# A change to a kernel

A Trainium2 kernel in raw Bass. Each change is traced through the code before it is run; then its result is given, and at the end why.

## The inputs

From the reference program:

~~~python
D_MODEL = 1024
BATCH = 1
SEQ = 256
DEPTH = 1
PLE_DIM = 256
EPS = 1e-6
LRU_WIDTH = 1024
LRU_BLOCKS = 8
LRU_BLOCK = LRU_WIDTH // LRU_BLOCKS
LRU_CONV = 4
LRU_C = 8.0
N_HEADS = 8
HEAD_DIM = 128
N_KV_HEADS = 2
GROUP = N_HEADS // N_KV_HEADS
ATTN_WIDTH = N_HEADS * HEAD_DIM
KV_WIDTH = N_KV_HEADS * HEAD_DIM
IDX_HEADS = 8
IDX_DIM = 64
TOPK_MAX = 256
Q_BLOCK = 128
N_BUCKETS = 32
MAX_DISTANCE = 128
D_FF = 3072
FFN_CONV = 3
IN_SPLITS = (LRU_WIDTH, LRU_WIDTH, ATTN_WIDTH, KV_WIDTH, KV_WIDTH,
             IDX_HEADS * IDX_DIM, IDX_DIM, IDX_HEADS, D_MODEL, D_MODEL)
IN_WIDTH = sum(IN_SPLITS)
CHUNK = 64
LEFT_CHUNKS = 8
BAND = (LEFT_CHUNKS + 1) * CHUNK
NEG = -1e30
A_HEADS = 8
A_HEAD_DIM = 64
A_WIDTH = A_HEADS * A_HEAD_DIM
REL_CLIP = 128
B_HEADS = 4
B_HEAD_DIM = 64
B_V_DIM = 2 * B_HEAD_DIM
B_QK_WIDTH = B_HEADS * 2 * B_HEAD_DIM
B_WIDTH = B_HEADS * B_V_DIM
T5_BUCKETS = 32
T5_MAX_DIST = 128
N_BRANCH = 2
D_FF_2 = 2816
_drawn_inputs = setup_inputs
def setup_inputs(seed=0):
    out = dict(first_inputs(seed))
    for name, value in second_inputs(seed + 1).items():
        if name != "x":
            out[name + "_2"] = value
    return out
def setup_inputs(seed=0):
    import zlib
    import numpy as np
    out = dict(_drawn_inputs(seed))
    spreads = {}
    factors = {'lru_conv_b': 3.221,
     'lru_ba': 64.0,
     'lru_bx': 40.198,
     'q_norm': 7.33,
     'k_norm': 8.0,
     'ffn_conv_b': 8.0,
     'ple_norm': 6.156,
     'ffn1_norm_2': 3.158,
     'b_gate_2': 8.0,
     'rel_bias_a_2': 22.392,
     'lambda_q2_2': 45.432,
     'lambda_k2_2': 200.0,
     'subln_g_2': 3.654,
     'ffn2_norm_2': 3.857,
     'lambda_k1_2': 2.898}
    for name, (base, spread) in spreads.items():
        noise = np.random.default_rng([zlib.crc32(name.encode()), seed]).standard_normal(out[name].shape)
        drawn = base * np.exp(spread * noise) if base else spread * noise
        out[name] = __import__('jax').numpy.asarray(drawn.astype(out[name].dtype))
    for name, factor in factors.items():
        out[name] = (out[name] * factor).astype(out[name].dtype)
    return out
~~~

## The kernel

This version passes the check below. Parts that the changes do not touch are left out, as marked.

~~~python
import math
from contextlib import ExitStack
import numpy as np
import concourse.bass as bass
from concourse import mybir
F32 = mybir.dt.float32
F32R = mybir.dt.float32r
ACT = mybir.ActivationFunctionType
ALU = mybir.AluOpType
AX = mybir.AxisListType.X
P = 128
T = 256
D = 1024
# ... lines 14 to 19 left out
H1, H2 = F1 // P, F2 // P
RING = 3
SLOT = 2048
# ... lines 23 to 50 left out
READ_BY = {e: [0] for e in "AD"}
# ... lines 52 to 71 left out
def slot(u):
    j = down_index(u)
    return u % RING if j is None else (u - j + j // 2) % RING
# ... lines 75 to 147 left out
    both = np.where(rel > 0, 16, 0) + np.where(n < 8, n, np.minimum(large, 15))
    buckets = np.arange(32)[:, None]
    return np.concatenate([buckets == causal[None], buckets == both[None]], axis=1).astype(f)
def build(nc, A, onehots, out):
    with ExitStack() as ctx:
# ... lines 153 to 157 left out
        wh = sb("wh", [P, RING, SLOT], F32R)
        wl = sb("wl", [P, RING, SLOT], F32R)
# ... lines 160 to 177 left out
        ident = sb("ident", [P, P])
# ... lines 179 to 190 left out
        scrap = sb("scrap", [P, 1])
        rms = sb("rms", [P, 2])
        hrms = sb("hrms", [P, 8])
        qinv = sb("qinv", [P, 16])
        msq = sb("msq", [P, 2, 2])
        kgain = sb("kgain", [P, 1])
        table = sb("table", [8, 2, REL])
        psum = ctx.enter_context(nc.psum_tensor("psum", [P, 8, 512], F32))
        banks = [psum[:, i, :] for i in range(8)]
        score_bank = banks[3:5]
# ... lines 201 to 208 stand in the diff
        xtok = page_x[:, :, :].rearrange("p k t -> p (k t)").rearrange("p (i d) -> p i d", i=2)
        by_tokens = lambda page: page[:, :, :].rearrange("p k t -> p (k t)").rearrange("p (i d) -> p i d", i=2)
        residual = by_tokens(page_y)
        final_gain = bias8[:, 0:4, :].rearrange("p k t -> p (k t)")
        final_squares = by_tokens(page_q)
        conv, gate_b = page_x, page_x
        lgate, prod = page_g, page_g
        squares = page_y
        v1 = vals[:, 0:512]
        qidx = vals[:, 512:1536].rearrange("p (m t) -> p m t", m=4)
# ... lines 219 to 244 left out
        mm_done = sem("mm_done")
        read_a, read_d = sem("read_a"), sem("read_d")
# ... lines 247 to 287 left out
        residual_turned, residual_copied, final_gain_loaded = sem("residual_turned"), sem("residual_copied"), sem("final_gain_loaded")
        final_added, final_gained, final_sq, final_bias_ready = (
            sem("final_added"), sem("final_gained"), sem("final_sq"), sem("final_bias_ready"))
        final_root, final_inverse = sem("final_root"), sem("final_inverse")
        fin_copied, fin_copied_d, stored = sem("fin_copied"), sem("fin_copied_d"), sem("stored")
        block = ctx.enter_context(nc.Block())
        def group(u):
            return FIRST_GROUP[u]
# ... lines 296 to 334 left out
        def _(sp):
            xin = A["x"][0].rearrange("(i p) d -> p i d", p=P)
            for h in range(2):
                for i in range(2):
                    sp.dma_start(xtok[:, i, h * 512:(h + 1) * 512], xin[:, i, h * 512:(h + 1) * 512]).then_inc(x_loaded[h], 16)
# ... lines 340 to 351 left out
            def cols(name, c0, n=256):
# ... lines 353 to 466 left out
            for j in range(12):
                def pieces(slot, j=j):
                    k0, nk = final_tiles(j)
# ... lines 470 to 491 left out
        def o_view(t):
            if t < 12:
                i, heads = HEAD_GROUPS[t % 6]
                part = slice(0, P)
# ... lines 496 to 499 left out
            else:
                i, heads = DIFF_TILES[t - 12]
                part, tiles = slice(0, P), slice(4 + heads[0], 4 + heads[-1] + 1)
# ... lines 503 to 508 left out
        def _(act):
# ... lines 510 to 532 left out
            def norm_high(n):
                for k in range(K):
                    act.wait_ge(xn_done, K * WRITTEN[n] + k + 1)
                    high, _, t0 = normed(n)
# ... lines 537 to 543 left out
            def gained_high(k0, nk):
                for k in range(k0, k0 + nk):
                    act.wait_ge(x_turned, k // 2 + 1)
                    act.activation(hh[:, 16 + k, :], turned_x[k // 2][:, (k % 2) * T:(k % 2 + 1) * T], ACT.Copy,
                                   scale=param("mix_norm", k)).then_inc(ux_high, 1)
# ... lines 549 to 607 left out
            def exps(a):
# ... lines 609 to 611 left out
                for n in range(len(heads)):
                    part = logit[:, a % 4, n * w:(n + 1) * w]
# ... lines 614 to 622 left out
            def o_high(t):
                part, tiles, tok, src = o_view(t)
# ... lines 625 to 629 left out
            def first_tap(m):
                g = group(U[f"LX{m}"])
                group_done(g)
                for s in range(2):
                    n = 2 * m + s
                    act.activation(conv[:, n, :], bank(g)[:, s * T:(s + 1) * T], ACT.Identity, bias=param("lru_conv_b", n),
                                   scale=param("lru_conv_w", 24 + n)).then_inc(tap_done, 1)
# ... lines 637 to 704 left out
            def lru_tanhs(b, blocks):
# ... lines 706 to 708 left out
                for n in blocks:
# ... lines 710 to 712 left out
                    act.activation(li[:, n, :], bank(g)[:, T:2 * T], ACT.Tanh, bias=param("lru_bx", 4 * b + n),
                                   scale=0.5).then_inc(read_a, 1)
            def lru_exps(b, between=None):
                act.wait_ge(read_a, READ_BY["A"][group(U[f"RI{b}"]) + 4])
                lr = lru_r[b]
                for n in range(4):
                    c = cvec[:, 2, 4 * b + n:4 * b + n + 1]
                    act.activation(decay[:, n, :], lr[:, n, :], ACT.Exp, bias=c, scale=c).then_inc(lru_exp, 1)
# ... lines 721 to 723 left out
                for n in range(4):
                    c = cvec[:, 2, 4 * b + n:4 * b + n + 1]
                    act.activation(lr[:, n, :], lr[:, n, :], ACT.Tanh, bias=c, scale=c).then_inc(lru_exp, 1)
                act.activation(lsq[:, :, :], decay, ACT.Square).then_inc(lru_sq, 1)
            def lru_root(b):
                act.wait_ge(lru_m2, b + 1)
                act.activation(lru_r[b], lru_r[b], ACT.Sqrt, scale=-0.25).then_inc(lru_mult, 1)
            def y_high(b):
                act.wait_ge(lru_y, b + 1)
                act.activation(hh[:, 8 + 4 * b:12 + 4 * b, :], lru_i[b], ACT.Copy).then_inc(yh_done, 1)
# ... lines 734 to 740 left out
            for m in range(4):
# ... lines 742 to 754 left out
                elif m == 1:
                    act.wait_ge(read_a, READ_BY["A"][group(U["LG3"]) + 1])
# ... lines 757 to 764 left out
            for m in range(4):
# ... lines 766 to 770 left out
                act.activation(gate_b[:, 2 * m:2 * m + 2, :], gate_b[:, 2 * m:2 * m + 2, :], ACT.Tanh, scale=0.5)
# ... lines 772 to 774 left out
            for n in range(8):
                if n:
                    round_unit(U["YB"] + n + 2)
                if n < 7:
# ... lines 779 to 781 left out
                    act.activation(logit[:, n % 4, :].rearrange("p (a t) -> p a t", a=2), low_part(BRANCH_BASE[n]),
                                   ACT.Copy).then_inc(branch_low, 1)
            def merged_high(n, page):
                high = (xh, hh[:, 8:16, :])[n]
                for m in range(4):
                    act.wait_ge(merged_done, 4 * n + m + 1)
                    act.activation(high[:, 2 * m:2 * m + 2, :], page[:, 2 * m:2 * m + 2, :], ACT.Copy).then_inc(xh_done, 1)
            def unscaled_high(n, k0, nk):
                for k in range(k0, k0 + nk):
                    high, _, t0 = unscaled(n)
                    act.activation(high[:, t0 + k, :], x[:, k, :], ACT.Copy, scale=param(NORMS[n], k)).then_inc(ux_high, 1)
# ... lines 793 to 801 left out
            def out_squares(name, n):
                preload(ACT.Sqrt)
                for m in range(4):
                    round_unit(U[name] + m + 2)
                    if m < 3:
                        square_x(read_d, READ_BY["D"][group(U[name] + m) + 1], 2 * m, 2)
                        unscaled_high(n, 2 * m, 2)
                last_tiles(n, last_add, 1 if name == "WO" else 2, read_d, READ_BY["D"][group(U[name] + 3) + 1])
            merged_high(0, page_q)
            out_squares("WO", 1)
            round_unit(U["UP1"] + 2)
            rms_root(1)
            copy_inv(1)
# ... lines 815 to 821 stand in the diff
                    u, j = U[name] + r, r % 3
                    group_done(group(u), i)
                    act.activation(page_q[:, 2 * j:2 * j + 2, :], low_part(RING_BASE[j]), ACT.Copy).then_inc(low_copied, 1)
                def summed(r, i):
                    act.wait_ge(scaled, SCALED_BEFORE[n] + r + 1 + 3 * i)
                def activate(r, i=0):
                    j = r % 3
                    if conv_too:
                        act.wait_ge(taps, 2 * (r + 1) + 6 * i)
                        src = logit[:, j, 0:T]
                    else:
# ... lines 833 to 835 left out
                def first_tap_of(r, i=0):
# ... lines 837 to 839 left out
                    act.activation(logit[:, j, 0:T], page_x[:, 2 * j, :], ACT.Identity,
                                   bias=param("ffn_conv_b", row), scale=param("ffn_conv_w", row + 48)).then_inc(last_tap, 1)
# ... lines 842 to 861 left out
            def ffn_down(name, n):
                def square(c):
# ... lines 864 to 866 left out
                    act.wait_ge(read_d, READ_BY["D"][group(U[name]) + 3 * c + 3])
                    if n in UNSCALED:
                        act.activation(xh[:, c:c + 1, :], xc, ACT.Copy, scale=param(NORMS[n], c)).then_inc(ux_high, 1)
                    act.activation(squares[:, at:at + 1, :], xc, ACT.Square).then_inc(sq_done, 1)
# ... lines 871 to 908 left out
            def gate_tanh(e):
                h = half_number(e, 0)
                act.wait_ge(half_added, h + 2)
                act.activation(gate_tile(h), gate_tile(h), ACT.Tanh, bias=param("b_gate_2", h - 8), scale=0.5)
                act.activation(gate_tile(h + 1), gate_tile(h + 1), ACT.Tanh, bias=param("b_gate_2", h - 7), scale=0.5).then_inc(read_a, 1)
            va_in, vb_in = (v.rearrange("p (i d) -> p i d", i=2) for v in (va, vb))
            for e in range(20):
# ... lines 916 to 920 left out
                ps = bank(g)
# ... lines 922 to 927 left out
                elif e in (5, 11):
                    group_done(g)
                    for i in range(2):
                        act.activation((va_in if e < 6 else vb_in)[:, i, :], bank(g - 1 + i)[:, :], ACT.Copy).then_inc(read_a, 1)
# ... lines 932 to 939 left out
                elif t >= 12:
# ... lines 941 to 943 left out
                    act.activation(ob_raw(t, True), o_bank[:, 0:w], ACT.Square).then_inc(hsq, 1)
                    act.activation(ob_raw(t), o_bank[:, 0:w], ACT.Copy).then_inc(ob_copied, 1)
                if "S" in MIX2[e]:
                    exps(MIX2[e]["S"])
                    exps(MIX2[e]["S"] + 1)
# ... lines 949 to 956 left out
            merged_high(1, page_g)
            out_squares("WO2", 5)
            round_unit(U["UP3"] + 2)
            rms_root(5)
            copy_inv(5)
            ffn_up("UP3", ACT.Silu, H2, 5)
            u = U["FD"]
            for j in range(3, 8):
                round_unit(u + j)
                if j == 3:
# ... lines 967 to 975 stand in the diff
                round_unit(u + j)
            act.wait_ge(final_bias_ready, 1)
            o = out[0].rearrange("(i p) d -> p i d", p=P)
            for i in range(2):
                final_square(1, i)
# ... lines 981 to 986 stand in the diff
        @block.gpsimd
        def _(pool):
            pool.memset(ones[:, :], 1.0).then_inc(consts, 1)
            pool.memset(ident[:, :], 0.0).then_inc(pool_seq, 1)
            pool.memset(eps[:, :], EPS).then_inc(consts, 1)
            pool.memset(clip_table, 0.0).then_inc(consts, 1)
            pool.wait_ge(pool_seq, 1)
            pool.affine_select(out=ident[:, :], in_=ident[:, :], compare_op=ALU.not_equal, fill=1.0, base=0,
                               pattern=[[-1, P]], channel_multiplier=1).then_inc(consts, 1)
            def split_norm(n, name):
                for k in range(POOL_LOWS[n]):
                    pool.wait_ge(xh_done, HI[name] + k + 1)
                    high, low, t0 = normed(n)
                    pool.tensor_tensor(low[:, t0 + k, :], squares[:, k, :], high[:, t0 + k, :].bitcast(F32), ALU.subtract).then_inc(lo_done, 1)
# ... lines 1001 to 1012 left out
            def split(high, low, src):
                pool.tensor_copy(high, src).then_inc(hi_done, 1)
                seq[0] += 1
                pool.wait_ge(hi_done, seq[0])
                pool.tensor_tensor(low, src, high.bitcast(F32), ALU.subtract).then_inc(lo_done, 1)
# ... lines 1018 to 1023 left out
            def split_merged(name, page, high, low):
                for m in range(4):
                    pool.wait_ge(xh_done, HI[name] + m + 1)
                    pool.tensor_tensor(low[:, 2 * m:2 * m + 2, :], page[:, 2 * m:2 * m + 2, :],
                                       high[:, 2 * m:2 * m + 2, :].bitcast(F32), ALU.subtract).then_inc(lo_done, 1)
            def split_hidden(name, n_hidden, prods):
                base = seq[0]
                def one(r, i):
                    j = r + 3 * i if isinstance(i, int) else None
                    pool.wait_ge(prod_done, prods + r + 1 + 3 * i)
                    at = bass.ds(i * 3 + r + HIDDEN[name], 1) if j is None else slice(j + HIDDEN[name], j + HIDDEN[name] + 1)
                    high, low = parts[:, at, 0, :], parts[:, at, 1, :]
                    src = prod[:, r % 3:r % 3 + 1, :]
                    pool.tensor_copy(high, src).then_inc(hi_done, 1)
                    pool.wait_ge(hi_done, base + r + 1 + 3 * i)
                    pool.tensor_tensor(low, src, high.bitcast(F32), ALU.subtract).then_inc(lo_done, 1)
# ... lines 1040 to 1045 left out
            def add_squares(n, tiles):
                for j, (k, event) in enumerate(tiles):
                    pool.wait_ge(sq_done, SQ[n] + event)
                    if n > 1 or j:
                        pool.wait_ge(added, ADDED[n] + j)
                    pool.tensor_tensor(squares[:, 0, :], squares[:, 0, :], squares[:, k, :], ALU.add).then_inc(added, 1)
            def add_squares_down(n):
                with pool.Fori(0, 3) as c2:
                    for r in range(2):
                        pool.wait_ge(sq_done, SQ[n] + 2 + r + c2 * 2)
                        pool.wait_ge(added, ADDED[n] + r + c2 * 2)
                        pool.tensor_tensor(squares[:, 0, :], squares[:, 0, :], squares[:, 1 + r, :], ALU.add).then_inc(added, 1)
# ... lines 1058 to 1063 left out
            pool.wait_ge(mm_done, group(U["PR"]) - 2)
# ... lines 1065 to 1074 left out
        def _(dve):
            seq = [0]
            def mark(ins):
                ins.then_inc(dve_seq, 1)
                seq[0] += 1
                return seq[0]
            def need(n):
                dve.wait_ge(dve_seq, n)
            def rest_unit(u, i3=0):
                dve.wait_ge(rounded, u + 1 + 3 * i3)
                dve.tensor_tensor(place(wl, u), place(raw, u), place(wh, u).bitcast(F32), ALU.subtract).then_inc(rest, 1)
            def rest_half(u, s, signal, event, value):
                dve.wait_ge(event, value)
                part = [t[:, u % RING, :].rearrange("p (k n) -> p k n", n=256)[:, :, s * P:(s + 1) * P] for t in (wl, raw, wh)]
                dve.tensor_tensor(part[0], part[1], part[2].bitcast(F32), ALU.subtract).then_inc(signal, 1)
            def norm_inverse(n):
                dve.wait_ge(root_done, n + 1)
                dve.reciprocal(rms[:, :], rms[:, :]).then_inc(inv_ready, 1)
            def norm_tiles(n):
# ... lines 1094 to 1102 left out
                for k in range(POOL_LOWS[n], K):
                    dve.wait_ge(xh_done, HI[f"N{n}"] + k + 1)
                    high, low, t0 = normed(n)
                    dve.tensor_tensor(low[:, t0 + k, :], squares[:, k, :], high[:, t0 + k, :].bitcast(F32), ALU.subtract).then_inc(late_lows, 1)
# ... lines 1107 to 1109 left out
            def unscaled_low(n, k0, nk):
                high, low, t0 = unscaled(n)
                for k in range(k0, k0 + nk):
                    dve.wait_ge(ux_high, 8 * UNSCALED[n] + k + 1)
                    dve.scalar_tensor_tensor(out=low[:, t0 + k, :], in0=x[:, k, :], scalar=param(NORMS[n], k),
                                             in1=high[:, t0 + k, :].bitcast(F32), op0=ALU.mult, op1=ALU.subtract).then_inc(ux_low, 1)
# ... lines 1116 to 1281 left out
            def o_low(t):
                part, tiles, tok, src = o_view(t)
# ... lines 1284 to 1286 left out
            def conv_rest(m):
                dve.wait_ge(conv_high, m + 1)
                part = slice(2 * m, 2 * m + 2)
# ... lines 1290 to 1390 left out
            def gated(name, m, page, ps=None):
                g = group(U[name]) + m
                ps = bank(g) if ps is None else ps
                dve.wait_ge(mm_done, g + 1)
                part = page[:, 2 * m:2 * m + 2, :].rearrange("p a t -> p (a t)")
                dve.scalar_tensor_tensor(out=part, in0=part, scalar=1.0, in1=ps[:, :], op0=ALU.add,
                                         op1=ALU.mult).then_inc(read_d, 1)
            def gated_sum(n, page):
# ... lines 1399 to 1404 left out
                part = page[:, 2 * m:2 * m + 2, :].rearrange("p a t -> p (a t)")
# ... lines 1406 to 1422 left out
            def add_out(name, n):
                for m in range(4):
                    u = U[name] + m
                    dve.wait_ge(mm_done, group(u) + 1)
                    if m < 3:
                        part = x[:, 2 * m:2 * m + 2, :]
# ... lines 1429 to 1434 left out
                    else:
                        for s, signal in ((0, last_add), (1, read_d)):
                            part = x[:, 6 + s, :]
# ... lines 1438 to 1441 left out
            def ffn_up(name, n_hidden, acts, lows, with_conv, n):
# ... lines 1443 to 1447 left out
                def scale_unit(r, i):
                    j = r % 3
                    if with_conv:
                        dve.wait_ge(read_d, READ_BY["D"][group(U[name]) + r + 1] + 3 * i)
                        dve.wait_ge(inv_copied, UNSCALED[n] + 1)
                        for half_of, signal in ((0, scaled), (1, value_scaled)):
                            part = page_x[:, 2 * j + half_of, :]
# ... lines 1455 to 1499 left out
            def ffn_down(name, scale, n=None):
                g = group(U[name])
                downs = ("DN1", "DN2").index(name)
                def add(c):
                    xc = x[:, c:c + 1, :]
                    dve.wait_ge(mm_done, g + chunk_done(name, c))
                    main, low = main_part(down_base(name, c), 1), low_part(down_base(name, c), 1)
                    first = dve.scalar_tensor_tensor(out=xc, in0=main, scalar=scale, in1=xc, op0=ALU.mult, op1=ALU.add)
                    if c == 7:
                        first.then_inc(read_d, 1)
# ... lines 1510 to 1512 left out
                    dve.scalar_tensor_tensor(out=xc, in0=low, scalar=scale, in1=xc, op0=ALU.mult, op1=ALU.add).then_inc(read_d, 1)
# ... lines 1514 to 1530 left out
            for m in range(4):
                part, pr = page_x[:, 2 * m:2 * m + 2, :], page_g[:, 2 * m:2 * m + 2, :]
                for n, (a, b) in enumerate(((0, 2),) if m < 3 else ((0, 1), (1, 2))):
                    if m == 3 and n == 0:
                        dve.wait_ge(gate_half, 1)
                    else:
                        dve.wait_ge(read_a, READ_BY["A"][group(U["PG"] + m) + 1])
                    at = 2 * (m + n)
                    dve.tensor_tensor(part[:, a:b], part[:, a:b], pr[:, a:b], ALU.mult).then_inc(ple_mul, 1)
                    dve.wait_ge(ple_mul, at + 1)
                    xp = x[:, 2 * m + a:2 * m + b, :]
                    dve.tensor_tensor(xp, xp, part[:, a:b], ALU.add).then_inc(ple_mul, 1)
# ... lines 1543 to 1549 left out
            for e in range(3):
                g = group(U["QA"]) + e
                dve.wait_ge(mm_done, g + 1)
# ... lines 1553 to 1559 left out
                ins.then_inc(read_d, 1)
# ... lines 1561 to 1563 left out
            for e in range(20):
# ... lines 1565 to 1568 left out
                if e in HALVED:
                    for s in range(2):
# ... lines 1571 to 1573 left out
                        else:
                            dve.wait_ge(mm_done, group(U["QA"]) + e + 1)
                        dst = by_half(gate_tile(h)) if e < 8 else gate_tile(h)
                        dve.tensor_reduce(dst, both_parts(gate_bank(h), e < 8), AX, ALU.add).then_inc(half_added, 1)
# ... lines 1578 to 1589 left out
            dve.wait_ge(read_a, READ_BY["A"][group(U["BA"])])
# ... lines 1591 to 1596 left out
                    for t in (12, 13, 14):
                        o_low(t)
                name, page = (("BA", page_g), ("BB", page_x))[e // 2]
                for m in (2 * (e % 2), 2 * (e % 2) + 1):
                    gated(name, m, page)
                    if e >= 2:
                        merge(m, page_g, "BB")
                if e == 1:
                    rest_unit(U["BA"] + e + 2)
            add_out("WO2", 5)
# ... lines 1607 to 1637 stand in the diff
            def three(ps, slot, w0, high, low, first, last):
                w = wh[:, slot, w0:w0 + P]
                mm(ps, w, high, start=first, stop=False)
                mm(ps, w, low, start=False, stop=False)
                return mm(ps, wl[:, slot, w0:w0 + P], high, start=False, stop=last)
            def split_product(ps, slot, w0, both, first, last):
                w = wh[:, slot, w0:w0 + P]
                mm(ps, w, both.rearrange("p h t -> p (h t)"), start=first, stop=False)
                return mm(ps[:, 0:T], wl[:, slot, w0:w0 + P], both[:, 0, :], start=False, stop=last)
            def split_half(u, s, base, both, t0=0, before=None, ks=range(K)):
                for k in ks:
                    if before:
                        before(k)
                    ins = split_product(banks[base + s], u % RING, k * 256 + s * P, both[:, t0 + k, :, :], k == 0, k == K - 1)
                return ins
            def both_halves(u, base, both, t0=0, ks=range(K), before=None):
                for k in ks:
                    if before:
                        before(k)
                    for s in range(2):
                        w = k * 256 + s * P
                        mm(banks[base + s], wh[:, u % RING, w:w + P], both[:, t0 + k, :, :].rearrange("p h t -> p (h t)"),
                           start=(k == 0), stop=False)
                for k in ks:
                    for s in range(2):
                        w = k * 256 + s * P
                        ins = mm(banks[base + s][:, 0:T], wl[:, u % RING, w:w + P], both[:, t0 + k, 0, :],
                                 start=False, stop=(k == K - 1))
                return ins
            def split_pair(u, base, i3=0, both=xx, t0=0):
                unit_ready(u, i3)
                both_halves(u, base, both, t0).then_inc(mm_done, 1)
            def bank_free(g):
                if g in (group(U["PR"]), group(U["PR"]) + 1, group(U["PR"]) + 2):
                    pe.wait_ge(read_d, READ_BY["D"][group(U["DN1"])])
                elif group(U["QA"]) <= g < group(U["QA"]) + 3:
                    pe.wait_ge(read_d, READ_BY["D"][(group(U["UP2"]) + 3, group(U["DN2"]) + 21, group(U["DN2"]) + 24)[g - group(U["QA"])]])
# ... lines 1675 to 1678 left out
                elif g >= 3 and LAST_READER[g - 3] != "-":
                    e = LAST_READER[g - 3]
                    pe.wait_ge(read_a if e == "A" else read_d, READ_BY[e][g - 2])
            def unit_ready(u, i3=0):
                pe.wait_ge(rest, u + 1 + 3 * i3)
            def half_pair(u, s, passes=(0, 1, 2), before=None, high=xh, low=xl, t0=0, final=2, ks=range(K)):
                for k in ks:
                    if before:
                        before(k)
                    for j in passes:
                        w = (wl if j == 2 else wh)[:, u % RING, k * 256 + s * P:k * 256 + s * P + P]
                        ins = mm(bank(group(u))[:, s * T:(s + 1) * T], w, (low if j == 1 else high)[:, t0 + k, :],
# ... lines 1691 to 1700 left out
            def first_pairs(u, name, both, t0):
# ... lines 1702 to 1710 left out
                for m, v in enumerate((u, u + 1)):
# ... lines 1712 to 1716 left out
                    split_half(v, 1, OUT_BASE[m], both, t0).then_inc(mm_done, 1)
            def pair(u, i3=0, free=True, parts=(xh, xl, 0), between=None):
# ... lines 1719 to 1726 left out
                half_pair(u, 1, **x_parts).then_inc(mm_done, 1)
            def tokens(u, parts=(xh, xl, 0)):
                high, low, t0 = parts
# ... lines 1730 to 1733 left out
                for i in range(2):
                    ps = bank(g)[:, i * 256:(i + 1) * 256]
# ... lines 1736 to 1741 left out
                ins.then_inc(mm_done, 1)
            def tokens_wide(u, b, parts):
                high, low, t0 = parts
# ... lines 1745 to 1748 left out
                for i in range(2):
                    ps, tok = bank(group(u) - b + i)[:, :], slice(i * P, i * P + P)
# ... lines 1751 to 1756 left out
                ins.then_inc(mm_done, 1)
# ... lines 1758 to 1761 left out
            def first_two(u, n):
# ... lines 1763 to 1769 left out
                half_pair(u, 1, **x_parts).then_inc(mm_done, 1)
# ... lines 1771 to 1933 left out
            def turn(t):
# ... lines 1935 to 1937 left out
                slot = t % 4 if t < 12 else (2 * (t - 12) + 1) % 4
# ... lines 1939 to 1941 left out
            def values(t):
                part, _, _, _ = o_view(t)
# ... lines 1944 to 1976 left out
            pe.wait_ge(read_d, READ_BY["D"][group(U["QI"]) + 2])
# ... lines 1978 to 1995 left out
            pe.wait_ge(read_a, READ_BY["A"][group(U["Q"] + 3) + 1])
# ... lines 1997 to 2008 left out
            def lru_gates(b):
                u = U[f"RI{b}"]
                unit_ready(u)
                for n in range(4):
# ... lines 2013 to 2018 left out
                    ins.then_inc(mm_done, 1)
# ... lines 2020 to 2030 left out
            for m in range(4):
                u = U["GB"] + m
                unit_ready(u)
                for s in range(2):
                    h = 2 * m + s
                    if h < 3:
                        pe.wait_ge(read_a, READ_BY["A"][group(U["GB"]) - 2 + h])
                    else:
                        pe.wait_ge(gate_b_added, h - 2)
                    for k in range(K):
                        mm(gate_b_bank(h), wh[:, u % RING, k * 256 + s * P:k * 256 + s * P + P], xx[:, k, :, :].rearrange("p h t -> p (h t)"),
                           start=(k == 0), stop=False)
                    for k in range(K):
                        ins = mm(gate_b_bank(h)[:, 0:T], wl[:, u % RING, k * 256 + s * P:k * 256 + s * P + P], xx[:, k, 0, :],
                                 start=False, stop=(k == K - 1))
                    ins.then_inc((gate_b_half, mm_done)[s], 1)
            def branch_unit(n, t0):
# ... lines 2048 to 2051 left out
                elif n > 2:
                    pe.wait_ge(read_d, READ_BY["D"][group(U["YB"]) + n - 2])
                if n < 7:
                    both_halves(u, BRANCH_BASE[n], hx, t0).then_inc(mm_done, 1)
                    return
                for s in range(2):
                    for k in range(K):
                        ins = three(banks[0][:, s * T:(s + 1) * T], u % RING, k * 256 + s * P, hh[:, t0 + k, :], hl[:, t0 + k, :],
                                    k == 0, k == K - 1)
                ins.then_inc(mm_done, 1)
# ... lines 2062 to 2067 left out
            pe.wait_ge(read_d, READ_BY["D"][group(U["YA"]) + 3])
            def out_product(name, parts, both, t0):
# ... lines 2070 to 2073 left out
                for s in range(2):
                    for k in range(K):
                        ins = three(banks[0][:, s * T:(s + 1) * T], u % RING, k * 256 + s * P, both[:, t0 + k, 0, :], both[:, t0 + k, 1, :],
                                    k == 0, k == K - 1)
                ins.then_inc(mm_done, 1)
            out_product("WO", "MRG1", xx, 0)
            def ffn_up(name, n_hidden, n):
# ... lines 2081 to 2085 left out
                with pe.Fori(0, (single - begun) // 3) as i:
                    for r in range(3):
                        pe.wait_ge(read_d, READ_BY["D"][g0 + begun + r - 2] + 3 * i)
                        split_pair(u0 + begun + r, RING_BASE[r], i, both)
                for r in range(single, n_hidden):
                    pe.wait_ge(read_d, READ_BY["D"][g0 + r - 2])
                    split_pair(u0 + r, RING_BASE[r % 3], 0, both)
                    if name == "UP3" and r < n_hidden - 2:
                        turn_residual(r - single)
            def turn_residual(h):
                for i in range(2):
                    if h:
                        pe.wait_ge(residual_copied, i + 1)
# ... lines 2099 to 2105 stand in the diff
                def product(h, i, j):
                    u = u0 + j
                    k0, nk = final_tiles(j)
                    ps, tok = final_banks[h][i][:, :], slice(i * P, i * P + P)
# ... lines 2110 to 2118 stand in the diff
                    unit_ready(u0 + j)
# ... lines 2120 to 2126 stand in the diff
                    product(1, 1, j).then_inc(mm_done, 1)
                unit_ready(u0 + 11)
                for i in range(2):
                    product(1, i, 10)
                    product(1, i, 11).then_inc(mm_done, 1)
            def ffn_down(name, pieces, lows, n):
                u0, g0 = U[name], group(U[name])
                hidden = parts[:, HIDDEN["UP" + name[2]]:H1 + K, :, :]
                for j, (c, r) in enumerate(DOWN_ORDER[name]):
                    u, nk, k0 = u0 + j, pieces[r], sum(pieces[:r])
                    ps, w0 = banks[down_base(name, c)], half(u) * SLOT // 2
                    if r == 0:
                        pe.wait_ge(read_d, READ_BY["D"][g0] + c - 2)
                    unit_ready(u)
                    if c == 0 and r < 2:
                        pe.wait_ge(lo_done, lows + k0 + nk)
                    if c == 7:
                        for k in range(nk):
                            ins = three(ps[:, 0:T], slot(u), w0 + k * P, hidden[:, k0 + k, 0, :], hidden[:, k0 + k, 1, :],
                                        k0 + k == 0, k0 + k == sum(pieces) - 1)
                    else:
                        for k in range(nk):
                            if c == 0 and r == 2:
                                pe.wait_ge(lo_done, lows + k0 + k + 1)
                            mm(ps, wh[:, slot(u), w0 + k * P:w0 + k * P + P],
                               hidden[:, k0 + k, :, :].rearrange("p h t -> p (h t)"), start=(k0 + k == 0), stop=False)
                        for k in range(nk):
                            ins = mm(ps[:, 0:T], wl[:, slot(u), w0 + k * P:w0 + k * P + P], hidden[:, k0 + k, 0, :],
                                     start=False, stop=(k0 + k == sum(pieces) - 1))
                    ins.then_inc(mm_done, 1)
# ... lines 2157 to 2162 left out
            for m in range(4):
                g = group(U["PR"]) + m
                bank_free(g)
                for s in range(2):
                    for k in range(2):
                        ins = three(bank(g)[:, s * T:(s + 1) * T], U["PR"] % RING, k * D + (2 * m + s) * P, hh[:, k, :], hl[:, k, :],
                                    k == 0, k == 1)
                ins.then_inc(mm_done, 1)
# ... lines 2171 to 2179 left out
            half_pair(U["PG"], 1, high=hh, low=hl, t0=16).then_inc(mm_done, 1)
            for m in range(1, 4):
                pair(U["PG"] + m, parts=normed(2))
            ffn_up("UP2", H2, 3)
            ffn_down("DN2", (8, 7, 7), LO["H2"], 4)
            def gate_unit(e):
                u = U["QA"] + e
                unit_ready(u)
                for s in range(2):
                    h = half_number(e, s)
                    if h < 3:
                        pe.wait_ge(read_a, READ_BY["A"][group(U["QA"]) + 3 + h + 1])
                    elif h in (9, 10):
                        pe.wait_ge(read_a, READ_BY["A"][group(U["QA"]) + h + 1 + 1])
# ... lines 2194 to 2201 left out
                    ins.then_inc((half_done, mm_done)[s], 1)
            for e in range(20):
# ... lines 2204 to 2216 left out
                if e == 6:
                    pe.wait_ge(read_d, READ_BY["D"][group(U["QA"]) + 3])
                    pe.wait_ge(read_a, READ_BY["A"][group(U["VA"] + 2)])
                if e == 12:
                    pe.wait_ge(read_a, READ_BY["A"][group(U["VB"] + 2)])
# ... lines 2222 to 2229 left out
            def branch(u, t0, between=None):
                unit_ready(u)
                for m in range(2):
# ... lines 2233 to 2240 left out
                    ins.then_inc(mm_done, 1)
# ... lines 2242 to 2280 left out
~~~

## The check

Each version is built for the chip and then run in the instruction-level simulator with its race detector on. The run must end, and the outputs must be finite and agree with the reference within bounds. A version can fail by a data race, a semaphore race, a deadlock, NaN or inf, wrong values, a read of memory that it has not written, or a refusal by the build. The simulator fills memory that was never written with NaN and refuses most reads of bytes that still belong to an earlier tile.

## Change 1, to the kernel above

~~~diff
--- before.py
+++ after.py
@@ -201,8 +201,8 @@
         turn_bank, o_bank, stat_bank = banks[5], banks[6], banks[7]
         sum_banks = (stat_bank, o_bank)
         turned_x = (banks[3], banks[4], banks[5], banks[6])
-        final_banks = ((banks[2], banks[3]), (banks[0], banks[1]))
         residual_banks = (o_bank, stat_bank)
+        final_banks = ((banks[2], banks[3]), residual_banks)
         table1 = nc.dram_tensor("table1", (8, REL), F32).ap()
         table2 = nc.dram_tensor("table2", (8, REL), F32).ap()
         table3 = nc.dram_tensor("table3", (4, REL), F32).ap()
@@ -815,7 +815,10 @@
             def copy_residual(h):
                 for i in range(2):
                     act.wait_ge(residual_turned, 2 * h + i + 1)
-                    act.activation(residual[:, i, h * 512:(h + 1) * 512], residual_banks[i][:, :], ACT.Copy).then_inc(residual_copied, 1)
+                    if h:
+                        act.activation(residual_banks[i][:, :], residual_banks[i][:, :], ACT.Copy, scale=2.0).then_inc(residual_copied, 1)
+                    else:
+                        act.activation(residual[:, i, 0:512], residual_banks[i][:, :], ACT.Copy).then_inc(residual_copied, 1)
             def ffn_up(name, func, n_hidden, n):
                 conv_too = func == ACT.Gelu_apprx_tanh
                 def copy_low(r, i=0):
@@ -967,9 +970,14 @@
                     preload(ACT.Sqrt)
             round_unit(u + 8)
             def final_square(h, i):
-                act.wait_ge(final_added, 2 * h + i + 1)
-                act.activation(final_squares[:, i, h * 512:(h + 1) * 512], residual[:, i, h * 512:(h + 1) * 512], ACT.Square,
-                               accum_out=msq[:, h, i:i + 1]).then_inc(final_sq, 1)
+                if h:
+                    act.wait_ge(mm_done, group(u) + 11 + i)
+                    act.activation(final_squares[:, i, 512:1024], final_banks[1][i][:, :], ACT.Square, scale=0.5,
+                                   accum_out=msq[:, 1, i:i + 1]).then_inc(final_sq, 1)
+                    return
+                act.wait_ge(final_added, i + 1)
+                act.activation(final_squares[:, i, 0:512], residual[:, i, 0:512], ACT.Square,
+                               accum_out=msq[:, 0, i:i + 1]).then_inc(final_sq, 1)
             final_square(0, 0)
             final_square(0, 1)
             for j in range(9, 12):
@@ -981,6 +989,7 @@
                 act.wait_ge(final_sq, 3 + i)
                 act.activation(rms[:, i:i + 1], msq[:, 1, i:i + 1], ACT.Sqrt, bias=final_bias[:, i:i + 1], scale=1.0 / D).then_inc(final_root, 1)
                 act.wait_ge(final_inverse, i + 1)
+                act.wait_ge(final_gained, i + 1)
                 act.activation(xtok[:, i, 0:512], xtok[:, i, 0:512], ACT.Copy, scale=rms[:, i:i + 1]).then_inc(fin_copied, 1)
             act.wait_ge(fin_copied, 2)
             act.dma_start(o[:, 1, 0:512], xtok[:, 1, 0:512]).then_inc(stored, 16)
@@ -1607,31 +1616,31 @@
             norm_behind(5, U["UP3"])
             ffn_up("UP3", H2, H1 + H2, "H3", False, 5)
             u, g = U["FD"], group(U["FD"])
-            def final_add(h, i, event):
-                cols = slice(h * 512, (h + 1) * 512)
+            def final_add(i, event):
                 dve.wait_ge(mm_done, event)
-                part = residual[:, i, cols]
-                ins = dve.scalar_tensor_tensor(out=part, in0=final_banks[h][i][:, :], scalar=0.5, in1=part, op0=ALU.mult, op1=ALU.add)
+                part = residual[:, i, 0:512]
+                ins = dve.scalar_tensor_tensor(out=part, in0=final_banks[0][i][:, :], scalar=0.5, in1=part, op0=ALU.mult, op1=ALU.add)
                 ins.then_inc(final_added, 1)
-                dve.wait_ge(final_added, 2 * h + i + 1)
-                dve.tensor_tensor(xtok[:, i, cols], part, final_gain[:, cols], ALU.mult).then_inc(final_gained, 1)
+                dve.wait_ge(final_added, i + 1)
+                dve.tensor_tensor(xtok[:, i, 0:512], part, final_gain[:, 0:512], ALU.mult).then_inc(final_gained, 1)
             for j in range(3, 8):
                 rest_unit(u + j)
             dve.wait_ge(residual_copied, 4)
             dve.wait_ge(final_gain_loaded, 16)
-            final_add(0, 0, g + 6)
-            final_add(0, 1, g + 6)
+            gain_halved = mark(dve.tensor_scalar(final_gain[:, 512:1024], final_gain[:, 512:1024], 0.5, None, ALU.mult))
+            final_add(0, g + 6)
+            final_add(1, g + 6)
             for j in range(8, 12):
                 rest_unit(u + j)
             dve.wait_ge(final_sq, 2)
             dve.tensor_scalar(final_bias[:, :], msq[:, 0, :], 1.0 / D, EPS, ALU.mult, ALU.add).then_inc(final_bias_ready, 1)
+            need(gain_halved)
             for i in range(2):
-                final_add(1, i, g + 11 + i)
                 dve.wait_ge(final_root, i + 1)
                 dve.reciprocal(rms[:, i:i + 1], rms[:, i:i + 1]).then_inc(final_inverse, 1)
                 dve.wait_ge(final_inverse, i + 1)
-                dve.wait_ge(final_gained, 3 + i)
-                dve.tensor_scalar(xtok[:, i, 512:1024], xtok[:, i, 512:1024], rms[:, i:i + 1], None, ALU.mult).then_inc(fin_copied_d, 1)
+                dve.scalar_tensor_tensor(out=xtok[:, i, 512:1024], in0=final_banks[1][i][:, :], scalar=rms[:, i:i + 1],
+                                         in1=final_gain[:, 512:1024], op0=ALU.mult, op1=ALU.mult).then_inc(fin_copied_d, 1)
         @block.tensor
         def _(pe):
             mm = pe.matmul
@@ -2099,7 +2108,8 @@
                     else:
                         pe.wait_ge(inv_copied, UNSCALED[5] + 1)
                     for kk in range(4):
-                        ins = pe.transpose(residual_banks[i][:, kk * P:(kk + 1) * P], x[:, 4 * h + kk, i * P:(i + 1) * P], ident[:, :])
+                        ins = mm(residual_banks[i][:, kk * P:(kk + 1) * P], x[:, 4 * h + kk, i * P:(i + 1) * P], ident[:, :],
+                                 is_transpose=True, start=(h == 0 or kk == 0), stop=(h == 0 or kk == 3))
                     ins.then_inc(residual_turned, 1)
             def final_down():
                 u0, g_up = U["FD"], group(U["UP3"])
@@ -2110,9 +2120,9 @@
                     for k in range(nk):
                         c = slice(k * 512, k * 512 + 512)
                         high, low = parts[:, HIDDEN["UP3"] + k0 + k, 0, tok], parts[:, HIDDEN["UP3"] + k0 + k, 1, tok]
-                        mm(ps, high, wh[:, slot(u), c], start=(k0 + k == 0), stop=False)
-                        mm(ps, high, wl[:, slot(u), c], start=False, stop=False)
-                        ins = mm(ps, low, wh[:, slot(u), c], start=False, stop=(k0 + k == H2 - 1))
+                        mm(ps, high, wh[:, slot(u), c], start=(h == 0 and k0 + k == 0), stop=False, skip_group_check=(h == 1))
+                        mm(ps, high, wl[:, slot(u), c], start=False, stop=False, skip_group_check=(h == 1))
+                        ins = mm(ps, low, wh[:, slot(u), c], start=False, stop=(k0 + k == H2 - 1), skip_group_check=(h == 1))
                     return ins
                 pe.wait_ge(read_d, READ_BY["D"][g_up + H2 - 2])
                 for j in range(6):
@@ -2120,7 +2130,7 @@
                     pe.wait_ge(lo_done, LO["H3"] + sum(final_tiles(j)))
                     product(0, 0, j)
                     product(0, 1, j).then_inc(mm_done, 1)
-                pe.wait_ge(read_d, READ_BY["D"][g_up + H2])
+                pe.wait_ge(residual_copied, 4)
                 for j in range(6, 10):
                     unit_ready(u0 + j)
                     product(1, 0, j)
~~~

### Trace

1. The diff, in order.
 - `final_banks[1]` moves from banks 0 and 1 to `residual_banks`, which are banks 6 and 7.
 - `copy_residual(1)` now doubles banks 6 and 7 in place on ScalarE. `residual[:, i, 512:1024]` is no longer written.
 - `final_square(1, i)` reads PSUM with scale 0.5 and waits on `mm_done`.
 - ScalarE gains a wait on `final_gained` before its final copy.
 - VectorE keeps `final_add` for half 0 only, halves `final_gain[:, 512:1024]`, and writes the second output half straight from PSUM.
 - The residual transposes become `mm(..., is_transpose=True)` with explicit start and stop.
 - Half-1 products never start a group and skip the group check.
 - The PE wait before j = 6 becomes `residual_copied >= 4`.

2. Arithmetic of the new half. The bank holds R after the transposes, 2R after the copy, and 2R + M after the products. The old value was R + 0.5M. Squaring with `scale=0.5` gives (R + 0.5M)². The output is (2R + M) · rms · (gain/2), which equals the old product. Half 0 keeps its 0.5 and its full gain, because only columns 512:1024 are halved. The factors agree.

3. Do the written bits let the products add onto the seed? For h = 1, `start=(h == 0 or kk == 0)` gives True, False, False, False. The transpose at kk = 0 clears the whole 2 KiB bank over all four quadrants, since its output covers 128 partitions, then sets columns 0:128. The one at kk = 1 finds columns 128:256 clear, so it overwrites and sets them; kk = 2 and 3 do the same up to column 512. All 512 bits are then set. The Trainium skill's PSUM page says an fp32 transpose did set its bits, with the exception only for bf16 or fp8 outputs; `x` is added to as a plain tile and `ident` and `psum` are F32. The stale h = 0 data cannot be added to, because the kk = 0 start cleared its bits.

4. Does the ScalarE doubling spoil this? The same page warns that a nonzero ScalarE seed is only kept where the bit is set, and that those writes neither set nor clear bits. Here the bits are set by step 3, so the first product with `start=(h == 0 and k0 + k == 0)`, False for h = 1, adds M onto 2R. ScalarE reads and writes PSUM as 4-byte fp32, which is legal.

5. Does anything write banks 6 and 7 between the seed and the last product? The half-0 products go to banks 2 and 3. The remaining UP3 units use `RING_BASE[r % 3]`, each a pair of banks. Its values are not printed, but those units already ran between a residual transpose and its copy. Apart from the half-1 products, PE's visible writes to `o_bank` and `stat_bank` in the tail are the residual turns only; the statistic sums for norm 5 precede `pe.wait_ge(inv_copied, UNSCALED[5] + 1)`. No printed line clobbers the seed.

6. Order of PE against ScalarE on those banks. The h = 1 transpose waits `residual_copied >= i + 1`, so bank 6 waits for 1 and bank 7 for 2. Copy (1, i) waits `residual_turned >= 2 + i + 1`, so 3 and 4. The first product on them, at j = 6, follows `pe.wait_ge(residual_copied, 4)`. That is the fourth increment, by the doubling of bank 7. Seed before product is closed by that line.

7. What did the replaced wait `READ_BY["D"][g_up + H2]` protect? It freed banks 0 and 1 from their UP3 reads. Those banks are not written by FD any longer. The hidden tiles are still covered: at j = 5 `lo_done` reaches the sum of `final_tiles(5)`, the same line as before, and j = 6 to 11 reuse the same tiles. Weights still wait in `unit_ready(u0 + j)`. Nothing else hangs on the lost wait.

8. Counts of `mm_done`. j = 0 to 9 give g+1 to g+10; `product(1, 0, 11)` gives g+11 and `product(1, 1, 11)` gives g+12. ScalarE waits `group(u) + 11 + i`: 11 for bank 6, 12 for bank 7. While ScalarE squares bank 6, PE may be writing bank 7, a different bank.

9. VectorE lost its own `mm_done` wait. Its read of bank 6 + i follows `final_root >= i + 1`. That increment comes from the Sqrt, which waits `final_sq >= 3 + i`, from the Square that waited for `mm_done`. So both the PE writes and the ScalarE read of that bank are complete. For i = 0, ScalarE may be squaring bank 7 while VectorE reads bank 6; these are disjoint.

10. Operands of the new `scalar_tensor_tensor`: one PSUM tensor, one SBUF tensor, an fp32 `[P, 1]` scalar, all 512 wide. One PSUM input is allowed. The reciprocal-to-scalar hazard is closed by `dve.wait_ge(final_inverse, i + 1)`.

11. The halved gain. It follows `final_gain_loaded >= 16`, and the read follows `need(gain_halved)`. Whether `seq[0]` stays equal to `dve_seq` through left-out looped code is not printed. An exact count makes this wait sufficient. `final_add(0, ...)` reads columns 0:512 only.

12. ScalarE's copy of `xtok[:, i, 0:512]`. The old code had VectorE wait `final_gained >= 3 + i` only after issuing the inverse, but the half-1 `final_added` chain stood earlier. Now `act.wait_ge(final_gained, i + 1)` names the write directly. Two increments occur in total, and the waits are 1 and 2, so no hang. The second-half `xtok` bytes are written once and the SP store lines for them are left out; `fin_copied_d` keeps its two increments.

13. Are unwritten bytes read? `residual[:, i, 512:1024]` is read neither by `final_square(1, i)` nor by VectorE now. `msq[:, 1, i]` is written before the Sqrt by `final_sq >= 3 + i`. `final_bias` still needs `final_sq >= 2`, both from half 0.

14. Deadlock? PE at j = 6 waits for ScalarE copies that depend only on the UP3-phase turns. VectorE needs `residual_copied` 4 and then `mm_done` g+6, and PE reaches g+6 before its new wait. The chain for the tail is PE, ScalarE, VectorE, with no return edge to PE.

15. Could the group check object? The transposes at kk = 1 to 3 continue, without skipping the check, a group opened in the same bank at kk = 0 and stopped at kk = 3. The products onto a stopped group carry `skip_group_check`. The Trainium skill does not say how such a check tracks regions; no printed line shows a refusal.

16. Weighing. No fault follows from the printed lines. The riskiest access is the half-1 product adding onto a ScalarE-written seed; it is closed by the single start at kk = 0 and by `pe.wait_ge(residual_copied, 4)`. The residual doubts are the group check on the transposes and the unseen `dve_seq` bookkeeping. The forecast is a pass.

Verdict before the run: it passes the check (chance of passing: 79 in 100).

### Result

The version passed the check. It also gave the right result on a Trainium2 chip.

## Why change 1 passed

A near version failed with a data race:

~~~text
PsumBankConflict: PSUM bank conflict (core 0): Activation READ(psum) and the earlier DVE READ(psum) both use PSUM bank 6, partitions 0-31, and nothing orders them: the earlier instruction is DVE instruction #935 and engine Activation is only synchronized with DVE instructions through #934.
[cut]
~~~

From that version to this one (the hunks that bear on the fault; one other is left out):

~~~diff
--- before.py
+++ after.py
@@ -1616,33 +1617,29 @@
             ffn_up("UP3", H2, H1 + H2, "H3", False, 5)
             u, g = U["FD"], group(U["FD"])
-            def final_add(h, i, event):
-                cols = slice(h * 512, (h + 1) * 512)
+            def final_add(i, event):
                 dve.wait_ge(mm_done, event)
-                if h:
-                    dve.scalar_tensor_tensor(out=xtok[:, i, cols], in0=final_banks[1][i][:, :], scalar=0.5, in1=final_gain[:, cols],
-                                             op0=ALU.mult, op1=ALU.mult).then_inc(final_gained, 1)
-                    return
-                part = residual[:, i, cols]
-                ins = dve.scalar_tensor_tensor(out=part, in0=final_banks[h][i][:, :], scalar=0.5, in1=part, op0=ALU.mult, op1=ALU.add)
+                part = residual[:, i, 0:512]
+                ins = dve.scalar_tensor_tensor(out=part, in0=final_banks[0][i][:, :], scalar=0.5, in1=part, op0=ALU.mult, op1=ALU.add)
                 ins.then_inc(final_added, 1)
-                dve.wait_ge(final_added, 2 * h + i + 1)
-                dve.tensor_tensor(xtok[:, i, cols], part, final_gain[:, cols], ALU.mult).then_inc(final_gained, 1)
+                dve.wait_ge(final_added, i + 1)
+                dve.tensor_tensor(xtok[:, i, 0:512], part, final_gain[:, 0:512], ALU.mult).then_inc(final_gained, 1)
             for j in range(3, 8):
                 rest_unit(u + j)
             dve.wait_ge(residual_copied, 4)
             dve.wait_ge(final_gain_loaded, 16)
-            final_add(0, 0, g + 6)
-            final_add(0, 1, g + 6)
+            gain_halved = mark(dve.tensor_scalar(final_gain[:, 512:1024], final_gain[:, 512:1024], 0.5, None, ALU.mult))
+            final_add(0, g + 6)
+            final_add(1, g + 6)
             for j in range(8, 12):
                 rest_unit(u + j)
             dve.wait_ge(final_sq, 2)
             dve.tensor_scalar(final_bias[:, :], msq[:, 0, :], 1.0 / D, EPS, ALU.mult, ALU.add).then_inc(final_bias_ready, 1)
+            need(gain_halved)
             for i in range(2):
-                final_add(1, i, g + 11 + i)
                 dve.wait_ge(final_root, i + 1)
                 dve.reciprocal(rms[:, i:i + 1], rms[:, i:i + 1]).then_inc(final_inverse, 1)
                 dve.wait_ge(final_inverse, i + 1)
-                dve.wait_ge(final_gained, 3 + i)
-                dve.tensor_scalar(xtok[:, i, 512:1024], xtok[:, i, 512:1024], rms[:, i:i + 1], None, ALU.mult).then_inc(fin_copied_d, 1)
+                dve.scalar_tensor_tensor(out=xtok[:, i, 512:1024], in0=final_banks[1][i][:, :], scalar=rms[:, i:i + 1],
+                                         in1=final_gain[:, 512:1024], op0=ALU.mult, op1=ALU.mult).then_inc(fin_copied_d, 1)
         @block.tensor
         def _(pe):
~~~

The change seeds banks 6 and 7 with 2R, adds the half-1 products there, and lets both ScalarE and VectorE read each finished sum. The easiest break is the overlap of those two reads.

ScalarE's Square waits only `mm_done, group(u) + 11 + i`. In this version VectorE's read of `final_banks[1][i]` sits behind `dve.wait_ge(final_root, i + 1)`. That root waits `final_sq, 3 + i`, so the Square of the bank has completed first.

The near version read the bank in `final_add(1, i, g + 11 + i)`, placed before the `final_root` wait. Both engines were then released by the same matmul count. The message reports exactly this: Activation READ against an earlier DVE READ in bank 6, nothing ordering them. DVE #935 is likely that read for i = 0, and the Activation read likely the Square.

The message states the conflict rule. The Trainium skill's PSUM page agrees that read against read on one bank and quadrant collides, and reports the error and wrong data on a chip. The near version on a chip: not run.

The sum itself holds because only kk = 0 of the half-1 transposes has start true and the half-1 products never start. The seed therefore survives, as the passing result confirms.

The trace in hindsight. The forecast was right. Step 9 decided it: it follows `final_root`, `final_sq` and `mm_done`, and closes the pair that raced in the near version. Step 16 ranked the seeded sum as riskiest instead.

Step 14 is false in "no return edge to PE". VectorE's `rest_unit(u + j)` for j = 8 to 11 follows `final_add` and feeds PE's `unit_ready(u0 + j)`. There is no cycle because g+6 is signalled at j = 5.

Step 5 (the UP3 bank pairs), step 7 (what the old wait freed) and step 3 (how `x` is declared) rested partly on left-out lines. The result settles the doubts in steps 11 and 15: the `dve_seq` count raised no fault, and the group check raised none either.

To carry over. When two engines read a PSUM bank straight after the matmuls, check that one read waits for the other's completion, not just for the shared matmul count. Two reads of one bank and quadrant conflict as well.
